# A change to a kernel

A Trainium2 kernel in raw Bass. Each change is traced through the code before it is run; then its result is given, and at the end why.

## The inputs

From the reference program:

~~~python
D_MODEL = 1024
BATCH = 1
SEQ = 512
DEPTH = 1
CHUNK = 64
Q_BLOCK = 128
EPS = 1e-6
D_MIX = D_MODEL
M_HEADS = 4
M_WIDTH = D_MIX // 2
M_HEAD_DIM = M_WIDTH // M_HEADS
CONV_WIDTH = 4
A_HEADS = 4
A_WIDTH = D_MIX - M_WIDTH
A_HEAD_DIM = A_WIDTH // A_HEADS
A_QK_DIM = A_HEAD_DIM // 2
IN_SIZES = (2 * M_WIDTH, M_WIDTH, M_WIDTH, M_HEADS, M_HEADS, A_WIDTH, A_WIDTH, A_WIDTH)
IN_COLS = sum(IN_SIZES)
IN_SPLITS = tuple(int(s) for s in np.cumsum(IN_SIZES)[:-1])
N_GROUPS = 4
EXPERTS_PER_GROUP = 8
N_EXPERTS = N_GROUPS * EXPERTS_PER_GROUP
TOP_K = 2
D_EXPERT = D_MODEL // 2
MOE_BLOCK = 256
PLE_DIM = 256
MIX_WIDTH = D_MODEL
POOL_WIDTH = MIX_WIDTH // 2
POOL_WINDOWS = (2, 4, 8, 16)
N_POOL_GROUPS = len(POOL_WINDOWS)
POOL_GROUP = POOL_WIDTH // N_POOL_GROUPS
HEAD_DIM = 64
ATTN_WIDTH = MIX_WIDTH - POOL_WIDTH
N_Q_HEADS = ATTN_WIDTH // HEAD_DIM
N_KV_HEADS = 2
GQA_GROUP = N_Q_HEADS // N_KV_HEADS
KV_WIDTH = N_KV_HEADS * HEAD_DIM
WINDOW = 128
BLOCK = 128
def setup_inputs(seed=0):
    out = dict(first_inputs(seed))
    for name, value in second_inputs(seed + 1).items():
        if name != "x":
            out[name + "_2"] = value
    return out
def setup_inputs(seed=0):
    import zlib
    import numpy as np
    out = dict(_drawn_inputs(seed))
    spreads = {}
    factors = {'norm1_w': 2.843,
     'b_igate': 64.0,
     'conv_b': 4.494,
     'm_norm_w': 3.349,
     'q_norm_w': 5.755,
     'k_norm_w': 4.75,
     'lambda_q1': 5.272,
     'a_norm_w': 3.881,
     'norm2_w': 3.847,
     'b_group': 6.177,
     'b_expert': 4.472,
     'attn_sinks_2': 200.0,
     'ln1_b_2': 2.889,
     'ln2_b_2': 3.154,
     'b_ple_gate_2': 8.0}
    for name, (base, spread) in spreads.items():
        noise = np.random.default_rng([zlib.crc32(name.encode()), seed]).standard_normal(out[name].shape)
        drawn = base * np.exp(spread * noise) if base else spread * noise
        out[name] = __import__('jax').numpy.asarray(drawn.astype(out[name].dtype))
    for name, factor in factors.items():
        out[name] = (out[name] * factor).astype(out[name].dtype)
    return out
~~~

## The kernel

This version passes the check below. Parts that the changes do not touch are left out, as marked.

~~~python
from contextlib import ExitStack
import numpy as np
import concourse.bass as bass
from concourse import mybir
F32 = mybir.dt.float32
BF16 = mybir.dt.bfloat16
F32R = mybir.dt.float32r
I32 = mybir.dt.int32
ALU = mybir.AluOpType
ACT = mybir.ActivationFunctionType
AX = mybir.AxisListType.X
P = 128
T = 512
D = 1024
TT = T // P
DT = D // P
# ... lines 17 to 30 left out
PER_EXPERT_MAX = -(-T // BLK)
BLOCKS_MAX = 2 * T // BLK + NE
BLOCKS_HELD = BLOCKS_MAX + PER_EXPERT_MAX + 2
NO_ROW = 2 * T
# ... lines 35 to 38 left out
FFT = 4 * D // P
# ... lines 40 to 48 left out
FF_UNITS = [f"{u}{4 * h + n}" for h in range(2) for u in ("up", "down") for n in range(4)]
SPLIT_2 = FF_UNITS + ["gate0", "gate1"]
UNITS_2 = ["q2", "kv2", "pool2", "mix0", "mix1"] + FF_UNITS + ["gate0", "gate1", "ple"]
# ... lines 52 to 66 left out
def build(nc, A, out):
# ... lines 68 to 70 left out
    def sem(name):
        return ctx.enter_context(nc.semaphore(name))
    with ctx:
        base = -(-nc.sbuf_base // 32) * 32
        ring = sb("ring", [P, RING, UNIT])
        X = sb("X", [P, TT, D])
        HT = sb("HT", [P, DT, T])
        M = sb("M", [P, 17920])
        def as_r(name, a, *shape):
            return nc.alloc_sbuf_tensor_at(name, [P] + list(shape), F32R, offset=base + 4 * a)
        HT_AT = RING * UNIT + TT * D
        M_AT = HT_AT + DT * T
        ring_r = [as_r(f"ring_r{s}", s * UNIT, UNIT) for s in range(RING)]
# ... lines 84 to 89 left out
        wrow = sb("wrow", [HEADS, T])
# ... lines 91 to 95 left out
        st = sb("st", [P, 96])
# ... lines 97 to 107 left out
        def m(a, *shape):
            v = M[:, a:a + int(np.prod(shape))]
            if len(shape) == 2:
                v = v.rearrange("p (a b) -> p a b", a=shape[0])
            if len(shape) == 3:
                v = v.rearrange("p (a b c) -> p a b c", a=shape[0], b=shape[1])
            return v
        MV, MO = m(0, TT, 512), m(2048, TT, 512)
        QA, KA, AV = m(4096, HEADS, T), m(6144, HEADS, T), m(8192, TT, 512)
        MIXA = m(10240, HEADS, T)
        JUNK3 = m(12288, D)
        JUNK2 = m(0, 2, D)
# ... lines 120 to 124 left out
        RI, RF, RT, RB, RR, RM, REM = (m(14336 + 512 * k, T)[0:HEADS] for k in range(7))
# ... lines 126 to 131 left out
        QKM = X[:, :, :].rearrange("p t d -> p (t d)").rearrange("p (c t) -> p c t", c=8)
        HN = m(4096, TT, D)
# ... lines 134 to 149 left out
        XG, GAIN2 = m(0, D)[0:BLK], m(8576, D)
        XTS = as_r("XTS", M_AT + 1536, DT, 2, BLK)
# ... lines 152 to 155 left out
        HIDS = as_r("HIDS", M_AT + 14720, 2, FT, BLK)
        GUS = m(15872, 2, 512)
        HI = [as_r(f"hi{u}", a, UNIT) for u, a in enumerate((HT_AT, M_AT + UNIT, M_AT + 2 * UNIT))]
        YG = m(4096, 2, TT, D)
        BM = m(12288, W2_HEADS, 2 * P)
        DISTI = m(14336, 2 * P)
        Q2, K2, V2, U2, DP = m(0, PAIRS, T), m(2048, T), m(2560, TT, P), m(3072, 4, T), m(5120, 4, T)
        MIX2 = m(7168, DT, T)
        PW = m(11264, 2, T)
        SC2 = m(14336, 3, 2 * 2 * P).rearrange("p n (a k) -> p n a k", a=2)
        PT2 = m(15872, 2, 512)
        ATS = [as_r(f"ats{k}", M_AT + 8192 * k, FFT // 2, T) for k in range(2)]
        SQR = m(16384, 2, T)
        split_hi = [ring_r[k] for k in HI_SLOTS]
        HTS = [v[:, :].rearrange("p (k t) -> p k t", k=DT) for v in (ring_r[X_SLOT], HI[0])]
        LNB1, LNG1 = m(0, D), m(16384, D)
        WP2 = m(16896, 4, P)
# ... lines 173 to 182 stand in the diff
        full = [sem(f"bank_full{b}") for b in range(8)]
        empty = [sem(f"bank_empty{b}") for b in range(8)]
        slot_in = [sem(f"slot_in{s}") for s in range(RING)]
        unit_used = sem("unit_used")
        x_in = [sem(f"x_in{t}") for t in range(TT)]
        small_in = sem("small_in")
        wgates_in = sem("wgates_in")
        sink_in = sem("sink_in")
        router_in = sem("router_in")
        gain2_in = sem("gain2_in")
        consts = sem("consts")
        sumsq = sem("sumsq")
        ms_ready = sem("ms_ready")
# ... lines 196 to 241 left out
        yg_in = [sem(f"yg_in{t}") for t in range(TT)]
        x3_ready = sem("x3_ready")
        consts2 = sem("consts2")
        pool_step = sem("pool_step")
        wp_in = sem("wp_in")
        pool_ready = sem("pool_ready")
        nmax2 = sem("nmax2")
        exp2 = sem("exp2")
        pr2_ready = sem("pr2_ready")
        ln_in = sem("ln_in")
        ln_ready = sem("ln_ready")
        gates_read = sem("gates_read")
        x1_hi = sem("x1_hi")
# ... lines 255 to 260 stand in the diff
        ff_w_lo = sem("ff_w_lo")
        sqr_ready = sem("sqr_ready")
        at_hi = sem("at_hi")
        at_ready = sem("at_ready")
        late_in = sem("late_in")
        gate_act = sem("gate_act")
        out_ready = sem("out_ready")
        stored = sem("stored")
        turn, turns_of = {}, [0] * 8
        last_turn = {}
        def open_turn(pe, key, bank):
            turn[key] = (bank, turns_of[bank])
            if turns_of[bank]:
                pe.wait_ge(empty[bank], turns_of[bank])
            turns_of[bank] += 1
            return ps[:, bank, :]
        def fill_turn(ins, key):
            ins.then_inc(full[turn[key][0]], 1)
        def filled(eng, key):
            eng.wait_ge(full[turn[key][0]], turn[key][1] + 1)
            return ps[:, turn[key][0], :]
        def leave(ins, key):
            ins.then_inc(empty[turn[key][0]], 1)
        def left(eng, key):
            eng.wait_ge(empty[turn[key][0]], turn[key][1] + 1)
        place, slot_total = {}, [0] * RING
        for n, u in enumerate(UNITS_1):
# ... lines 288 to 294 left out
        for n, u in enumerate(UNITS_2):
# ... lines 296 to 325 left out
        def root(name, t):
            return ROOTS.index((name, t))
# ... lines 328 to 332 left out
        units_counted = [u for u in FF_UNITS if u[:-1] == "down" and u not in ("down3", "down7")]
# ... lines 334 to 338 left out
        def _(pe):
            def transposes(key, bank, src, n, width=P, idn=None):
                o = open_turn(pe, key, bank)
                idn = ident[:, :] if idn is None else idn
                for c in range(n):
                    ins = pe.transpose(o[:, c * width:(c + 1) * width], src[:, c * P:(c + 1) * P], idn)
                fill_turn(ins, key)
# ... lines 346 to 348 left out
            for t in range(TT):
                pe.wait_ge(xn_ready, t + 1)
                for c in range(2):
                    transposes(("h", t, c), 2 + (2 * t + c) % 4, X[:, t, c * 512:(c + 1) * 512], 4)
            pe.wait_ge(wgates_in, 16)
            o = open_turn(pe, "gates", 6)
# ... lines 355 to 362 left out
            fill_turn(ins, "gates")
            pe.wait_ge(lam_prod, 1)
            o = open_turn(pe, "lam", 7)
            fill_turn(pe.matmul(o[:, 0:2], ones[0:1, :], LAMP[:, 0:2], start=True, stop=True), "lam")
            jobs = [0]
            def project(u, n, key, channel_major, parts=(0, 1), bank=None):
# ... lines 369 to 373 left out
                if 0 in parts:
                    o = open_turn(pe, key, jobs[0] % 2 if bank is None else bank)
                    jobs[0] += 1
                o = ps[:, turn[key][0], :]
                for i, (wp, xp) in enumerate(((0, 0), (1, 0), (0, 1))):
# ... lines 379 to 387 left out
                if 1 in parts:
                    fill_turn(ins, key)
                    last_turn[u] = key
            for n in range(4):
                project("mq", n, ("mq", n), True)
                if n == 0:
                    left(pe, "gates")
                    for g, bank in ((0, 4), (1, 5)):
                        o = open_turn(pe, ("grow", g), bank)
# ... lines 397 to 399 left out
                        fill_turn(ins, ("grow", g))
# ... lines 401 to 403 left out
            o = open_turn(pe, "gcols", 4)
# ... lines 405 to 408 left out
            fill_turn(ins, "gcols")
            def normed_turn(k):
                left(pe, NORMED[k])
                transposes(("T",) + NORMED[k], 6 + k % 2, (ND, NM)[k % 2], HEADS)
            for k, (u, n) in enumerate(NORMED):
# ... lines 414 to 416 left out
            def scores(n):
# ... lines 418 to 420 left out
                if kind == "d":
                    if h == 0:
                        left(pe, ("T", "aq", i))
                        left(pe, ("T", "ak", i))
                    for c, bank in ((0, b0), (1, b1)):
                        r = slice(c * QK, (c + 1) * QK)
                        o = open_turn(pe, ("S", n, c), bank)
                        pe.matmul(o[:, 0:W], QA[r, h, i * P:W], KA[r, h, 0:W], start=True, stop=False)
                        fill_turn(pe.matmul(o[:, i * P:W], identb[:, :], maskk[:, :],
                                            start=False, stop=True), ("S", n, c))
                else:
                    if h == 0 and i:
                        pe.wait_ge(w_ready, i)
                    o = open_turn(pe, ("S", n, 0), b0)
                    pe.matmul(o[:, 0:W], headsel[:, h, :], wrow[:, 0:W], start=True, stop=False)
                    fill_turn(pe.matmul(o[:, i * P:W], identb[:, :], maskc[:, :],
# ... lines 437 to 439 left out
                    o = open_turn(pe, ("S", n, 1), b1)
                    fill_turn(pe.matmul(o[:, 0:W], QKM[:, h, i * P:W], QKM[:, HEADS + h, 0:W],
                                        start=True, stop=True), ("S", n, 1))
            def out_piece(c, t, k0, k1, bank):
                w = unit(pe, f"out{c}").rearrange("p (k c) -> p k c", k=DT)
                key = ("o", c, t)
                if k0 == 0:
# ... lines 447 to 449 left out
                    open_turn(pe, key, bank)
# ... lines 451 to 453 left out
                if k1 == DT:
                    fill_turn(ins, key)
# ... lines 456 to 470 left out
            def outputs(n):
# ... lines 472 to 479 left out
                if h == 0:
                    open_turn(pe, ("O", i, kind), O_BANKS[i % 2])
# ... lines 482 to 485 left out
                if h == HEADS - 1:
                    fill_turn(ins, ("O", i, kind))
# ... lines 488 to 526 left out
            open_turn(pe, "route", 7)
# ... lines 528 to 533 left out
            fill_turn(route(3), "route")
            pe.wait_ge(oh_ready, 1)
            o = open_turn(pe, "rank", 6)
# ... lines 537 to 540 left out
            fill_turn(ins, "rank")
            pe.wait_ge(slots_hot, 1)
            o = open_turn(pe, "slots", 7)
            for j in range(2 * TT):
                ins = pe.matmul(o[0:BLK, 0:BLOCKS_HELD], POS1H[:, j, :], BLKV[:, j, :], start=(j == 0), stop=(j == 2 * TT - 1))
            fill_turn(ins, "slots")
# ... lines 547 to 595 left out
            for t in range(TT):
                pe.wait_ge(x3_ready, t + 1)
                for c in range(2):
                    transposes(("x3", t, c), 2 + (2 * t + c) % 4, X[:, t, c * 512:(c + 1) * 512], 4)
# ... lines 600 to 603 left out
            for n in range(PAIRS):
                o = open_turn(pe, ("q2", n), n % 2)
                for k in range(DT):
                    ins = pe.matmul(o, w[:, k, n * P:(n + 1) * P], HT[:, k, :], start=(k == 0), stop=(k == DT - 1))
                fill_turn(ins, ("q2", n))
            last_turn["q2"] = ("q2", 3)
            w = unit(pe, "kv2")[:, 0:DT * 2 * P].rearrange("p (k c) -> p k c", k=DT)
            o = open_turn(pe, "k2", 0)
            for k in range(DT):
                ins = pe.matmul(o, w[:, k, 0:P], HT[:, k, :], start=(k == 0), stop=(k == DT - 1))
            fill_turn(ins, "k2")
            o = open_turn(pe, "v2", 1)
# ... lines 616 to 619 left out
            fill_turn(ins, "v2")
            last_turn["kv2"] = "v2"
            def pooled(n):
                for q in range(POOL_STEP * n, min(POOL_STEP * (n + 1), 4 * DT)):
# ... lines 624 to 627 left out
                    if k == 0:
                        open_turn(pe, ("u2", c), c % 2)
                    ins = pe.matmul(ps[:, c % 2, :], w[:, k, c * P:(c + 1) * P], HT[:, k, :],
                                    start=(k == 0), stop=(k == DT - 1))
                    if k == DT - 1:
                        fill_turn(ins, ("u2", c))
            last_turn["pool2"] = ("u2", 3)
            def scores2(n):
                i, j = divmod(n, PAIRS)
                lo = P if i == 0 else 0
                for a in range(2):
                    r = slice(a * QK, (a + 1) * QK)
                    o = open_turn(pe, ("S2", n, a), 2 + 2 * (n % 2) + a)
                    fill_turn(pe.matmul(o[:, lo:2 * P], Q2[r, j, i * P:(i + 1) * P],
                                        K2[r, (i - 1) * P + lo:(i + 1) * P], start=True, stop=True),
                              ("S2", n, a))
            def turned2(n):
                i, j = divmod(n, PAIRS)
                pe.wait_ge(pr2_ready, 2 * n + 2)
                o = open_turn(pe, ("PT", n), 6)
# ... lines 648 to 651 left out
                fill_turn(ins, ("PT", n))
            def outputs2(n):
# ... lines 654 to 657 left out
                if j == 0:
                    open_turn(pe, ("O2", i), 7)
# ... lines 660 to 666 left out
                if j == PAIRS - 1:
                    fill_turn(ins, ("O2", i))
# ... lines 669 to 681 left out
            for g in range(4):
                pe.wait_ge(pool_ready, g + 1)
                o = open_turn(pe, ("pw", g), g % 2)
                fill_turn(pe.matmul(o, WP2[:, g, :], DP[:, g, :], start=True, stop=True), ("pw", g))
# ... lines 686 to 688 left out
            for c in range(2):
                w = unit(pe, f"mix{c}").rearrange("p (k c) -> p k c", k=DT)
                for t in range(TT):
                    key = ("o2", c, t)
                    o = open_turn(pe, key, 2 + (c * TT + t) % 4)
# ... lines 694 to 696 left out
                    fill_turn(ins, key)
                last_turn[f"mix{c}"] = key
            for t in range(TT):
                pe.wait_ge(ln_ready, t + 1)
                for c in range(2):
                    transposes(("h1", t, c), 2 + (2 * t + c) % 4, X[:, t, c * 512:(c + 1) * 512], 4)
# ... lines 703 to 705 left out
            for j, u in enumerate(FF_UNITS):
# ... lines 707 to 709 left out
                if u[:-1] == "up":
# ... lines 711 to 713 left out
                    for f in range(4):
                        key = ("up", 4 * n + f)
                        o = open_turn(pe, key, f)
                        for i, (a, b) in enumerate(((0, 0), (1, 0), (0, 1))):
                            for k in range(DT):
                                ins = pe.matmul(o, w[a][:, k, f * P:(f + 1) * P], HTS[b][:, k, :],
                                                start=(i == 0 and k == 0), stop=(i == 2 and k == DT - 1))
                        fill_turn(ins, key)
                    last_turn[u] = key
                    continue
                w = [v.rearrange("p (k c) -> p k c", k=4) for v in w]
                if u == "down4":
                    pe.wait_ge(late_in, 64)
                    for t in range(TT):
                        transposes(("pt", t), 4 + t % 4, PIN[:, t, :], 2)
                if n % 4 == 0:
                    for t in range(TT):
                        for c in range(2):
                            open_turn(pe, ("dn", half_, t, c), 2 * t + c)
# ... lines 733 to 738 stand in the diff
                            ins = pe.matmul(ps[:, 2 * t + c, :], ATS[a][:, 4 * (n % 4) + k, t * P:(t + 1) * P],
                                            w[b][:, k, c * 512:(c + 1) * 512], start=(n % 4 == 0 and i == 0 and k == 0),
                                            stop=(n % 4 == 3 and i == 2 and k == 3))
                    return ins
                for t in range(TT):
                    for c in range(2):
# ... lines 745 to 761 stand in the diff
                pe.wait_ge(ff_w_hi, j + 1)
                pe.wait_ge(ff_w_lo, j + 1)
# ... lines 764 to 771 stand in the diff
                    fill_turn(ins, ("gt", n))
                    o = open_turn(pe, ("pl", n), 4 + n % 4)
                    for k in range(2):
                        ins = pe.matmul(o, PET[:, k, t * P:(t + 1) * P], wl[:, k, c * 512:(c + 1) * 512],
                                        start=(k == 0), stop=(k == 1))
                    fill_turn(ins, ("pl", n))
        @block.sync
        def _(sp):
            W1, W2, RT_ = A["w_in"][0], A["w_in_2"][0], None
            cols_of = {"mq": C_MQ, "mk": C_MK, "mo": C_MO, "aq": C_AQ, "ak": C_AK, "av": C_AV, "mv": C_MV}
            def load(u):
                s = place[u][0]
                dst = ring[:, s, :]
                k8 = dst.rearrange("p (k c) -> p k c", k=DT)
                def put(d, src):
                    sp.dma_start(d, src).then_inc(slot_in[s], 16)
                def columns(w, a, n):
                    return w[:, a:a + n].rearrange("(k p) c -> p k c", p=P)
                if u in cols_of:
                    put(k8, columns(W1, cols_of[u], 512))
                elif u.startswith("out"):
                    put(k8, columns(A["w_out"][0], 512 * int(u[3]), 512))
# ... lines 794 to 813 left out
                elif u == "ple":
                    put(dst[:, 0:2 * D].rearrange("p (k c) -> p k c", k=2),
# ... lines 816 to 837 left out
            for k, nm in enumerate(("lambda_q1", "lambda_k1", "lambda_q2", "lambda_k2")):
# ... lines 839 to 842 left out
            for n, u in enumerate(UNITS_1):
# ... lines 844 to 856 left out
            with sp.Fori(1, NE // 2) as ii:
                for odd in range(2):
                    for k, (s, dst, src) in enumerate(load_expert(2 * ii + odd, odd)):
                        freed(2 * ii + (odd - 2), k)
                        sp.dma_start(dst, src).then_inc(slot_in[s], 16)
            for n, u in enumerate(UNITS_2):
# ... lines 863 to 872 left out
            for n in range(2 * TT):
                c, t = divmod(n, TT)
                sp.wait_ge(out_ready, n + 1)
                sp.dma_start(res[:, t, c * 512:(c + 1) * 512], OUT2[:, t, c * 512:(c + 1) * 512]).then_inc(stored, 16)
            sp.wait_ge(stored, 16 * 2 * TT)
        @block.gpsimd
        def _(pool):
# ... lines 880 to 905 left out
            def roots(names, width):
                for nm in names:
                    r = root(*nm)
# ... lines 909 to 954 left out
            def gather_rows():
                pool.indirect_dma_start(
                    out=XG, out_offset=None, in_=h_rows,
                    in_offset=bass.IndirectOffsetOnAxis(idx[:, 0, 0:1], 0),
                    bounds_check=T - 1, oob_is_err=False).then_inc(rows_in, 16)
# ... lines 960 to 986 left out
            def step(ins, wait=True):
                ins.then_inc(pool_step, 1)
                done[0] += 1
                if wait:
                    pool.wait_ge(pool_step, done[0])
            for g, w in enumerate(POOL_WINDOWS):
                left(pool, ("u2", g))
                src, k, sh = U2[:, g, :], 0, 1
                while sh < w:
                    dst = PW[:, k, :]
                    step(pool.tensor_copy(dst[:, 0:sh], src[:, 0:sh]), False)
                    step(pool.tensor_tensor(dst[:, sh:T], src[:, sh:T], src[:, 0:T - sh], ALU.add))
                    src, k, sh = dst, 1 - k, 2 * sh
                dst = PW[:, k, :]
                step(pool.tensor_tensor(dst[:, 0:w], src[:, 0:w], inv16[:, 0:w], ALU.mult), False)
                step(pool.tensor_scalar(dst[:, w:T], src[:, w:T], 1.0 / w, None, ALU.mult))
# ... lines 1003 to 1013 stand in the diff
            def small(dst, src, s):
                act.dma_start(dst, src).then_inc(s, 16)
            for t in range(TT):
                act.dma_start(X[:, t, :], xt[:, t, :]).then_inc(x_in[t], 16)
            for t in range(TT):
                act.wait_ge(x_in[t], 16)
                if t >= 2:
                    act.wait_ge(sumsq, t - 1)
                act.activation(JUNK2[:, t % 2, :], X[:, t, :], ACT.Square, accum_out=st[:, t:t + 1]).then_inc(sumsq, 1)
            def unit_hi(units, j, before, s_hi):
                if before:
                    used_up(act, before)
                s, loads = place[units[j]]
                act.wait_ge(slot_in[s], loads)
                act.activation(split_hi[j % 2][:, :], ring[:, s, :], ACT.Copy).then_inc(s_hi, 1)
            def hi_1(j, part):
# ... lines 1030 to 1034 left out
                c = slice(part * UNIT // 2, (part + 1) * UNIT // 2)
                act.activation(split_hi[j % 2][:, c], ring[:, place[SPLIT_1[j]][0], c], ACT.Copy).then_inc(w1_hi, 1)
            hi_1(0, 0)
            hi_1(0, 1)
            for t in range(TT):
# ... lines 1040 to 1043 left out
                act.activation(HTS[0][:, :, t * P:(t + 1) * P], HT[:, :, t * P:(t + 1) * P], ACT.Copy).then_inc(x1_hi, 1)
# ... lines 1045 to 1069 left out
            def square_normed(k):
                if k >= 2:
                    act.wait_ge(ms_ready, root(*NORMED[k - 2]) + 1)
                act.activation(SQS[k % 2], filled(act, NORMED[k]), ACT.Square).then_inc(sumsq, 1)
            def normed_out(k):
                u, n = NORMED[k]
                key = ("T", u, n)
                q = filled(act, key).rearrange("p (h t) -> p h t", h=HEADS)
                dst, gain = (QA, R_QN) if u == "aq" else (KA, R_KN)
                leave(act.activation(dst[:, :, n * P:(n + 1) * P], q, ACT.Copy, scale=prm[:, gain:gain + 1]), key)
# ... lines 1080 to 1087 left out
            def exps(n):
                i, h, kind = ITEMS[n]
                W = (i + 1) * P
                if kind == "d":
# ... lines 1092 to 1094 left out
                    for c in range(2):
                        leave(act.activation(EE[:, c, 0:W], filled(act, ("S", n, c))[:, 0:W], ACT.Exp,
                                       bias=st[:, 18 + 8 * (n % 2) + c:19 + 8 * (n % 2) + c], scale=QK ** -0.5,
                                       accum_out=st[:, 20 + 8 * (n % 2) + c:21 + 8 * (n % 2) + c]), ("S", n, c))
# ... lines 1099 to 1105 left out
            def filled_out(q):
                u, t = FILL_1[q]
                dst, func = {"av": (AV, ACT.Copy), "mv": (MV, ACT.Copy), "mo": (MO, ACT.Sigmoid)}[u]
# ... lines 1109 to 1114 left out
            def final_out(i, kind):
# ... lines 1116 to 1118 left out
                leave(act.activation(dst[:, 0:HEADS, i * P:(i + 1) * P], q, ACT.Copy, scale=prm[:, gain:gain + 1]), key)
            def square_x(t):
                if t:
                    act.wait_ge(sumsq, TT + 8 + t)
                act.activation(JUNK3, X[:, t, :], ACT.Square, accum_out=st[:, 4 + t:5 + t]).then_inc(sumsq, 1)
            for n in range(len(ITEMS) + 2):
# ... lines 1125 to 1141 left out
                if 1 <= n <= N_D:
                    key, W = ("AT", n - 1), (ITEMS[n - 1][0] + 1) * P
                    leave(act.activation(ATD[:, 0:W], filled(act, key)[:, 0:W], ACT.Copy), key)
# ... lines 1145 to 1148 left out
                if n == N_D + 4:
                    act.dma_start(GAIN2, A["norm2_w"].to_broadcast([P, D])).then_inc(gain2_in, 16)
# ... lines 1151 to 1154 left out
                if n == len(ITEMS):
                    for t in range(2):
# ... lines 1157 to 1159 left out
                        act.activation(X[:, t, :], HN[:, t, :], ACT.Copy).then_inc(x_kept, 1)
# ... lines 1161 to 1175 left out
            def weights_hi(e, u, half_, odd):
# ... lines 1177 to 1179 left out
                c = slice(half_ * UNIT // 2, (half_ + 1) * UNIT // 2)
                act.activation(HI[u][:, c], ring[:, s, c], ACT.Copy).then_inc(w_hi, 1)
            def rows_hi(g):
                act.wait_ge(xt_full, g + 1)
                act.activation(XTS[:, :, 0, :], ps[:, 6, :].rearrange("p (k b) -> p k b", k=DT), ACT.Copy).then_inc(xt_hi, 1)
            def block_act(e, g, odd, last, ahead):
                def gate_or_up(u):
                    act.wait_ge((gate_full, up_full)[u], g + 1)
                    act.activation(GUS[:, u, :].rearrange("r (f p) -> r f p", f=FT),
                                   ps[:, u, :].rearrange("r (p f) -> r f p", f=FT), ACT.Copy).then_inc(gu_out, 1)
# ... lines 1190 to 1197 left out
                act.activation(HIDS[:, 0, :, :], HIDG, ACT.Copy).then_inc(hid_hi, 1)
# ... lines 1199 to 1204 left out
                for c in range(2):
                    act.wait_ge(y_full, g * 2 + (c + 1))
                    act.activation(YB[:, c, :], ps[0:BLK, 4 + c, :], ACT.Copy).then_inc(y_left, 1)
# ... lines 1208 to 1224 left out
            for t in range(TT):
                for k in range(2):
                    act.dma_start(YG[:, k, t, :], results[k * T + t * P:k * T + (t + 1) * P, :]).then_inc(yg_in[t], 16)
            for t in range(TT):
                leave(act.activation(HT[:, 0:4, t * P:(t + 1) * P],
                                     filled(act, ("x3", t, 0)).rearrange("p (k t) -> p k t", k=4), ACT.Copy), ("x3", t, 0))
            act.dma_start(WP2, A["w_pool_2"][0].rearrange("g c d -> c g d")).then_inc(wp_in, 16)
            for n in range(PAIRS):
                leave(act.activation(Q2[:, n, :], filled(act, ("q2", n)), ACT.Copy), ("q2", n))
            leave(act.activation(K2, filled(act, "k2"), ACT.Copy), "k2")
            leave(act.activation(V2, filled(act, "v2").rearrange("p (t d) -> p t d", t=TT), ACT.Copy), "v2")
            def pt_out(n):
# ... lines 1237 to 1239 left out
                leave(act.activation(dst, src, ACT.Copy), ("PT", n))
            for n in range(19):
                if n < 16:
# ... lines 1243 to 1245 left out
                    for a in range(2):
                        act.activation(SC2[:, n % 3, a, lo:], SC2[:, n % 3, a, lo:], ACT.Exp,
                                       bias=st[:, b + 2 + a:b + 3 + a], accum_out=st[:, b + 4 + a:b + 5 + a]).then_inc(exp2, 1)
                    act.activation(st[:, b + 6:b + 8], st[:, b + 6:b + 8], ACT.Exp).then_inc(exp2, 1)
                if 2 <= n <= 17:
                    pt_out(n - 2)
                for c in range(4):
                    if n == (DT * c + DT - 1) // POOL_STEP + 1:
                        leave(act.activation(U2[:, c, :], filled(act, ("u2", c)), ACT.Copy), ("u2", c))
                if n >= 6 and (n - 6) % 4 == 0:
                    i = (n - 6) // 4
                    leave(act.activation(MIX2[:, 4:8, i * P:(i + 1) * P],
                                         filled(act, ("O2", i)).rearrange("p (j q) -> p j q", j=PAIRS), ACT.Copy), ("O2", i))
            act.dma_start(LNB1, A["ln1_b_2"].to_broadcast([P, D])).then_inc(ln_in, 16)
            for g in range(4):
                leave(act.activation(MIX2[:, g, :], filled(act, ("pw", g)), ACT.Copy, scale=prm[:, R_PS + g:R_PS + g + 1]), ("pw", g))
            act.dma_start(LNG1, A["ln1_g_2"].to_broadcast([P, D])).then_inc(ln_in, 16)
            def ff_unit_hi(j):
                unit_hi(SPLIT_2, j, FF_UNITS[j - 2] if j >= 2 else f"mix{j}", ff_w_hi)
            ff_unit_hi(0)
            for t in range(TT):
                for c in range(2):
                    act.activation(HTS[0][:, 4 * c:4 * c + 4, t * P:(t + 1) * P],
                                   filled(act, ("h1", t, c)).rearrange("p (k t) -> p k t", k=4), ACT.Copy).then_inc(h1_hi, 1)
            for j, u in enumerate(FF_UNITS):
                ff_unit_hi(j + 1)
                if u[:-1] == "up":
                    for f in range(4 * int(u[-1]), 4 * int(u[-1]) + 4):
                        if f >= 2:
                            act.wait_ge(at_ready, f - 1)
                        leave(act.activation(SQR[:, f % 2, :], filled(act, ("up", f)), ACT.Relu), ("up", f))
                        act.wait_ge(sqr_ready, f + 1)
                        act.activation(ATS[0][:, f % 16, :], SQR[:, f % 2, :], ACT.Copy).then_inc(at_hi, 1)
                if u == "up7":
                    for dst, nm in ((LNG2, "ln2_g_2"), (LNB2, "ln2_b_2"), (BG, "b_ple_gate_2")):
                        act.dma_start(dst, A[nm].to_broadcast([P, D])).then_inc(late_in, 16)
                    act.dma_start(PIN, A["p_2"][0, 0].rearrange("(t p) c -> p t c", p=P)).then_inc(late_in, 16)
                    act.wait_ge(at_ready, FFT)
                    for t in range(TT):
                        leave(act.activation(PET[:, :, t * P:(t + 1) * P],
                                             filled(act, ("pt", t))[:, 0:2 * P].rearrange("p (k t) -> p k t", k=2), ACT.Copy), ("pt", t))
            for t in range(TT):
                for c in range(2):
# ... lines 1289 to 1297 stand in the diff
        @block.vector
        def _(vec):
            steps = [0]
            def step(ins):
                ins.then_inc(dve_step, 1)
                steps[0] += 1
                vec.wait_ge(dve_step, steps[0])
            def mean_square(r, src, n, width=1, eps=EPS):
                vec.tensor_scalar(msv[:, r, 0:width], src, 1.0 / n, eps, ALU.mult, ALU.add).then_inc(ms_ready, 1)
            def rooted(r):
                vec.wait_ge(root_done, r + 1)
                return rsv[:, r, :]
            vec.wait_ge(consts, N_CONSTS)
            step(vec.reciprocal(inv16[:, :], inv16[:, :]))
            def ms1(t):
                vec.wait_ge(sumsq, t + 1)
                mean_square(t, st[:, t:t + 1], D)
            ms1(0)
            for t in range(TT):
                if t + 1 < TT:
                    ms1(t + 1)
                vec.tensor_scalar(X[:, t, :], X[:, t, :], rooted(t)[:, 0:1], None, ALU.mult).then_inc(xn_ready, 1)
# ... lines 1320 to 1334 left out
            def unit_lo(units, j, s_hi, s_lo):
                s = place[units[j]][0]
                vec.wait_ge(s_hi, j + 1)
                vec.tensor_tensor(ring_r[s][:, :], ring[:, s, :], split_hi[j % 2][:, :].bitcast(F32),
                                  ALU.subtract).then_inc(s_lo, 1)
            def lo_1(j, part):
                s = place[SPLIT_1[j]][0]
                c = slice(part * UNIT // 2, (part + 1) * UNIT // 2)
                vec.wait_ge(w1_hi, 2 * j + part + 1)
                vec.tensor_tensor(ring_r[s][:, c], ring[:, s, c], split_hi[j % 2][:, c].bitcast(F32),
                                  ALU.subtract).then_inc(w1_lo, 1)
            lo_1(0, 0)
            lo_1(0, 1)
            for t in range(TT):
                vec.wait_ge(x1_hi, t + 1)
                a = (slice(None), slice(None), slice(t * P, (t + 1) * P))
                vec.tensor_tensor(HTS[1][a], HT[a], HTS[0][a].bitcast(F32), ALU.subtract).then_inc(x1_lo, 1)
            leave(vec.tensor_copy(GTOK, filled(vec, "gates")[:, 0:TT * 8].rearrange("p (t g) -> p t g", t=TT)), "gates")
            left(vec, "lam")
            step(vec.tensor_tensor(lamc[:, 3:4], lamc[:, 1:2], lamc[:, 0:1], ALU.subtract))
# ... lines 1355 to 1357 left out
            def conv(c):
# ... lines 1359 to 1364 left out
                for s in (1, 2, 3):
                    ins = vec.scalar_tensor_tensor(out=e[:, s:T], in0=p[:, 0:T - s], scalar=w[3 - s], in1=e[:, s:T],
# ... lines 1367 to 1376 left out
            step(vec.scalar_tensor_tensor(out=RF, in0=RF, scalar=0.0, in1=RT, op0=ALU.min, op1=ALU.subtract))
            for j in range(TT):
                s = slice(j * P, (j + 1) * P)
                step(vec.tensor_tensor_scan(RB[:, s], ones[0:HEADS, :], RF[:, s], 0.0, ALU.mult, ALU.add))
            step(vec.tensor_copy(rg[:, 8:8 + TT], RB[:, P - 1:T:P]))
            step(vec.tensor_tensor(wrow[:, :], RI, RB, ALU.subtract))
            step(vec.memset(rg[:, 2:6], 0.0))
            for i in range(TT):
                s = slice(i * P, (i + 1) * P)
# ... lines 1386 to 1405 left out
            for k, nm in enumerate(NORMED):
                vec.wait_ge(sumsq, TT + k + 1)
                p = filled(vec, nm).rearrange("p (g d) -> p g d", g=8)
                step(vec.tensor_reduce(st[:, 8:16], SQS[k % 2].rearrange("p (g d) -> p g d", g=8), AX, ALU.add))
                mean_square(root(*nm), st[:, 8:16], QK, 8)
                if k >= 2:
                    filled(vec, ("T",) + NORMED[k - 2])
                r = rooted(root(*nm)).unsqueeze(2).to_broadcast([P, 8, QK])
# ... lines 1414 to 1419 left out
            def maximum(n):
# ... lines 1421 to 1424 left out
                step(vec.tensor_reduce(st[:, b:b + 2], ps[:, b0:b0 + 2, 0:W], AX, ALU.max))
                vec.tensor_scalar(st[:, b + 2:b + 4], st[:, b:b + 2], -QK ** -0.5, None, ALU.mult).then_inc(nmax_ready, 1)
# ... lines 1427 to 1430 left out
            def decayed(n):
# ... lines 1432 to 1439 left out
                leave(vec.tensor_tensor_reduce(AM[n % 2][:, 0:W], filled(vec, ("S", n, 1))[:, 0:W], DD[:, 0:W], HD ** -0.5, 0.0,
                                               ALU.mult, ALU.add, st[:, d:d + 1]), ("S", n, 1))
            def mixed(n):
# ... lines 1443 to 1446 left out
                step(vec.reciprocal(st[:, b + 6:b + 8], st[:, b + 4:b + 6]))
                vec.tensor_scalar(EE[:, 0, 0:W], EE[:, 0, 0:W], st[:, b + 6:b + 7], None, ALU.mult).then_inc(dve_step, 1)
                steps[0] += 1
                step(vec.tensor_tensor(st[:, 81:82], st[:, b + 7:b + 8], lamc[:, 2:3], ALU.mult))
                if n >= 2:
                    filled(vec, ("AT", n - 2))
                vec.scalar_tensor_tensor(out=AD[n % 2][:, 0:W], in0=EE[:, 1, 0:W], scalar=st[:, 81:82], in1=EE[:, 0, 0:W],
# ... lines 1454 to 1459 left out
            def mean_final(i, kind):
                vec.wait_ge(fin_d_sq if kind == "d" else fin_m_sq, i + 1)
                step(vec.tensor_reduce(st[:, 84:88], heads_of(SQD if kind == "d" else SQM), AX, ALU.add))
                mean_square(root("f" + kind, i), st[:, 84:88], HD, HEADS)
            def final_root(i, kind):
                return rooted(root("f" + kind, i))[:, 0:HEADS].unsqueeze(2).to_broadcast([P, HEADS, HD])
# ... lines 1466 to 1470 left out
            def gated_m(i):
                d = 64 + 4 * (i % 2)
                step(vec.scalar_tensor_tensor(out=st[:, 72:76], in0=st[:, d:d + 4], scalar=-1.0, in1=st[:, d:d + 4],
                                              op0=ALU.mult, op1=ALU.max))
                step(vec.tensor_tensor(st[:, 72:76], st[:, 72:76], cols[:, 1, i, :], ALU.max))
                step(vec.reciprocal(st[:, 76:80], st[:, 72:76]))
                r = st[:, 76:80].unsqueeze(2).to_broadcast([P, HEADS, HD])
# ... lines 1478 to 1486 left out
            def residual(c, t):
                vec.wait_ge(x_in[t], 32)
                s = slice(c * 512, (c + 1) * 512)
                dst = HN if t < 2 else X
                leave(vec.tensor_tensor(dst[:, t, s], HN[:, t, s], filled(vec, ("o", c, t)), ALU.add), ("o", c, t))
            def ms2(t):
                vec.wait_ge(sumsq, TT + 8 + t + 1)
                mean_square(root("n2", t), st[:, 4 + t:5 + t], D)
            def normed_rows(t):
                vec.scalar_tensor_tensor(out=HN[:, t, :].rearrange("r (k p) -> r k p", k=DT),
                                         in0=X[:, t, :].rearrange("r (p k) -> r k p", k=DT),
                                         scalar=rooted(root("n2", t))[:, 0:1],
# ... lines 1499 to 1560 left out
            vec.tensor_tensor(D4, LG[:, :, 0:NG], over(RS[:, 0, :].unsqueeze(2), TT, NG), ALU.subtract).then_inc(r_dve, 1)
# ... lines 1562 to 1571 left out
            for k, oh in enumerate((OH1, OH2)):
# ... lines 1573 to 1581 left out
            vec.tensor_tensor(DM, RS[:, 3, :], RS[:, 2, :], ALU.subtract).then_inc(r_dve, 1)
# ... lines 1583 to 1598 left out
            step(vec.tensor_tensor(BEF, BEF, NB, ALU.subtract))
            step(vec.tensor_scalar(NB, BEF, float(BLK), None, ALU.mult))
            step(vec.tensor_tensor(RANK[:, 0:TT, :], RANK[:, 0:TT, :], over(NB.unsqueeze(1), TT, NE), ALU.add))
            for k, o in enumerate((O1F, O2F)):
# ... lines 1603 to 1614 left out
            step(vec.tensor_scalar(HALF2, ROWF, float(T), -float(T), ALU.is_ge, ALU.mult))
# ... lines 1616 to 1618 left out
            def weights_lo(e, u, odd, half_):
                s = expert_slots(odd)[u]
                c = slice(half_ * UNIT // 2, (half_ + 1) * UNIT // 2)
                vec.wait_ge(w_hi, e * 6 + (2 * u + half_ + 1))
                vec.tensor_tensor(ring_r[s][:, c], ring[:, s, c], HI[u][:, c].bitcast(F32),
                                  ALU.subtract).then_inc(w_lo, 1)
            def rows_lo(g):
                vec.wait_ge(xt_hi, g + 1)
                vec.tensor_tensor(XTS[:, :, 1, :], ps[:, 6, :].rearrange("p (k b) -> p k b", k=DT),
                                  XTS[:, :, 0, :].bitcast(F32), ALU.subtract).then_inc(xt_lo, 1)
            def block_vec(e, g, odd, last, ahead):
# ... lines 1630 to 1636 left out
                vec.tensor_tensor(HIDS[:, 1, :, :], HIDG, HIDS[:, 0, :, :].bitcast(F32), ALU.subtract).then_inc(hid_ready, 1)
# ... lines 1638 to 1650 left out
            for t in range(TT):
                vec.wait_ge(yg_in[t], 32)
                step(vec.scalar_tensor_tensor(out=X[:, t, :], in0=YG[:, 0, t, :], scalar=wts[:, 0, t:t + 1], in1=X[:, t, :],
                                              op0=ALU.mult, op1=ALU.add))
                vec.scalar_tensor_tensor(out=X[:, t, :], in0=YG[:, 1, t, :], scalar=wts[:, 1, t:t + 1], in1=X[:, t, :],
# ... lines 1656 to 1661 left out
            def biased(n):
# ... lines 1663 to 1673 left out
                step(vec.tensor_reduce(st[:, b:b + 2], SC2[:, n % 3, :, lo:], AX, ALU.max))
                step(vec.tensor_tensor(st[:, b:b + 2], st[:, b:b + 2], snk, ALU.max))
                step(vec.tensor_scalar(st[:, b + 2:b + 4], st[:, b:b + 2], -1.0, None, ALU.mult))
                vec.tensor_tensor(st[:, b + 6:b + 8], snk, st[:, b:b + 2], ALU.subtract).then_inc(nmax2, 1)
            def probabilities(n):
                lo, b = (P if n < PAIRS else 0), 32 + 8 * (n % 3)
                vec.wait_ge(exp2, 3 * n + 3)
                step(vec.tensor_tensor(st[:, b + 4:b + 6], st[:, b + 4:b + 6], st[:, b + 6:b + 8], ALU.add))
                step(vec.reciprocal(st[:, b + 4:b + 6], st[:, b + 4:b + 6]))
                for a in range(2):
                    vec.tensor_scalar(SC2[:, n % 3, a, lo:], SC2[:, n % 3, a, lo:], st[:, b + 4 + a:b + 5 + a], None,
# ... lines 1685 to 1688 left out
                if n:
                    probabilities(n - 1)
            def residual(c, t, key, scale=ALPHA):
                s = slice(c * 512, (c + 1) * 512)
                leave(vec.scalar_tensor_tensor(out=X[:, t, s], in0=X[:, t, s], scalar=scale, in1=filled(vec, key),
                                               op0=ALU.mult, op1=ALU.add), key)
            def ln_stats(name, t, key):
                b = 48 + 2 * t
                for c in range(2):
                    left(vec, ("o2", c, t) if key == "o2" else ("dn", 1, t, c))
                for c in range(2):
                    step(vec.bn_stats(bn[:, c, :], X[:, t, c * 512:(c + 1) * 512]))
                step(vec.bn_aggr(st[:, b:b + 2], bn[:, :, :].rearrange("p a b -> p (a b)")))
# ... lines 1702 to 1711 stand in the diff
                if c == 1:
                    ff_unit_lo(0)
                for t in range(TT):
                    residual(c, t, ("o2", c, t))
                    if c == 1:
                        ln_stats("l1", t, "o2")
            vec.wait_ge(ln_in, 32)
            for t in range(TT):
                ln_apply("l1", t, LNG1, LNB1)
            for t in range(TT):
                for c in range(2):
                    vec.wait_ge(h1_hi, 2 * t + c + 1)
                    a = (slice(None), slice(4 * c, 4 * c + 4), slice(t * P, (t + 1) * P))
                    leave(vec.tensor_tensor(HTS[1][a], filled(vec, ("h1", t, c)).rearrange("p (k t) -> p k t", k=4),
                                            HTS[0][a].bitcast(F32), ALU.subtract), ("h1", t, c))
            for j, u in enumerate(FF_UNITS):
                ff_unit_lo(j + 1)
                n = int(u[-1])
                if u[:-1] == "up":
                    for f in range(4 * n, 4 * n + 4):
                        left(vec, ("up", f))
                        vec.tensor_tensor(SQR[:, f % 2, :], SQR[:, f % 2, :], SQR[:, f % 2, :],
                                          ALU.mult).then_inc(sqr_ready, 1)
                        vec.wait_ge(at_hi, f + 1)
                        vec.tensor_tensor(ATS[1][:, f % 16, :], SQR[:, f % 2, :],
                                          ATS[0][:, f % 16, :].bitcast(F32), ALU.subtract).then_inc(at_ready, 1)
                elif u == "down3":
                    for t in range(TT):
# ... lines 1740 to 1751 stand in the diff
                    vec.wait_ge(out_ready, n - 1)
                leave(vec.tensor_tensor(GT[:, n % 2, :], filled(vec, ("gt", n)), BG[:, c * 512:(c + 1) * 512], ALU.add), ("gt", n))
            ff_unit_lo(len(FF_UNITS) + 1)
            gate_in_(0)
            for n in range(2 * TT):
                c, t = divmod(n, TT)
                s = slice(c * 512, (c + 1) * 512)
                if n + 1 < 2 * TT:
                    gate_in_(n + 1)
                vec.wait_ge(gate_act, n + 1)
                leave(vec.tensor_tensor(GT[:, n % 2, :], GT[:, n % 2, :], filled(vec, ("pl", n)), ALU.mult), ("pl", n))
                left(vec, ("pl", n))
                vec.tensor_tensor(OUT2[:, t, s], GT[:, n % 2, :], X[:, t, s], ALU.add).then_inc(out_ready, 1)
_OUT = (1, T, D)
# ... lines 1766 to 1778 left out
~~~

## The check

Each version is built for the chip and then run in the instruction-level simulator with its race detector on. The run must end, and the outputs must be finite and agree with the reference within bounds. A version can fail by a data race, a semaphore race, a deadlock, NaN or inf, wrong values, a read of memory that it has not written, or a refusal by the build. The simulator fills memory that was never written with NaN and refuses most reads of bytes that still belong to an earlier tile. The race detector takes semaphore waits and drains, with what follows from them, as order. Queue order serves between TensorE's matmuls and transposes, except in the row-tile case below; on another engine it does not order a compute instruction's write after an earlier compute instruction's read, whatever the distance. It also counts as data races, when nothing orders them, two engines on one PSUM bank and 32-partition quadrant, reads included; two matmuls from different row tiles of one tiling mode into one bank and quadrant; and two Pool instructions in which different Q7 cores both read or both write the same 16 partitions, the cores being counted from each operand's start partition. A wait on an engine's compute instruction covers its earlier compute instructions. Most reads of SBUF or PSUM bytes last written under another tensor's name are refused, padding included.

## Change 1, to the kernel above

~~~diff
--- before.py
+++ after.py
@@ -173,10 +173,9 @@
         LNG2, LNB2, BG = (HT[:, 2 * k:2 * k + 2, :].rearrange("p a b -> p (a b)") for k in range(3))
         PIN = HT[:, 6:8, :].rearrange("p a b -> p (a b)").rearrange("p (t c) -> p t c", t=TT)
         PET = m(16384, 2, T)
-        H5 = m(12288, DT, T)
-        H5S = [as_r(f"h5s{k}", M_AT + a, DT, T) for k, a in enumerate((0, 12288))]
+        H5S = [as_r(f"h5s{k}", M_AT + a, DT, T) for k, a in enumerate((0, 8192))]
         GT = m(4096, 2, 512)
-        OUT2 = m(8192, TT, D)
+        OUT2 = m(12288, TT, D)
         ps = ctx.enter_context(nc.psum_tensor("ps", [P, 8, 512], F32))
         h_rows = nc.dram_tensor("h_rows", [T, D], F32, kind="Internal").ap()
         results = nc.dram_tensor("results", [NO_ROW, D], F32, kind="Internal").ap()
@@ -255,6 +254,7 @@
         x1_lo = sem("x1_lo")
         w1_hi = sem("w1_hi")
         w1_lo = sem("w1_lo")
+        h5_hi = sem("h5_hi")
         h5_lo = sem("h5_lo")
         h1_hi = sem("h1_hi")
         ff_w_hi = sem("ff_w_hi")
@@ -733,6 +733,10 @@
                     pe.wait_ge(at_ready, 16 * half_ + 16)
                 pe.wait_ge(ff_w_hi, j + 1)
                 pe.wait_ge(ff_w_lo, j + 1)
+                def turn_ln2(t):
+                    pe.wait_ge(ln_ready, TT + t + 1)
+                    for c in range(2):
+                        transposes(("h5", t, c), 2 * t + c, X[:, t, c * 512:(c + 1) * 512], 4)
                 def products(t, c):
                     for i, (a, b) in enumerate(((0, 0), (1, 0), (0, 1))):
                         for k in range(4):
@@ -745,17 +749,14 @@
                         ins = products(t, c)
                         if n % 4 == 3:
                             fill_turn(ins, ("dn", half_, t, c))
+                    if n == 7 and t >= 2:
+                        turn_ln2(t - 2)
                 if n % 4 == 3:
                     last_turn[u] = ("dn", half_, TT - 1, 1)
                 else:
                     ins.then_inc(unit_used, 1)
             for t in range(TT):
-                pe.wait_ge(ln_ready, TT + t + 1)
-                for c in range(2):
-                    transposes(("h5", t, c), 2 * t + c, X[:, t, c * 512:(c + 1) * 512], 4)
-            for t in range(TT):
                 left(pe, ("pt", t))
-            pe.wait_ge(h5_lo, 2 * TT)
             wl = unit(pe, "ple")[:, 0:2 * D].rearrange("p (k c) -> p k c", k=2)
             for c in range(2):
                 j = SPLIT_2.index(f"gate{c}")
@@ -764,8 +765,14 @@
                 w = [v[:, :].rearrange("p (k c) -> p k c", k=DT) for v in (split_hi[j % 2], ring_r[place[f"gate{c}"][0]])]
                 for t in range(TT):
                     n = c * TT + t
+                    if c == 0:
+                        if 1 <= t < TT - 1:
+                            turn_ln2(t + 1)
+                        pe.wait_ge(h5_hi, 2 * t + 2)
                     o = open_turn(pe, ("gt", n), n % 4)
                     for i, (a, b) in enumerate(((0, 0), (0, 1), (1, 0))):
+                        if c == 0 and a == 1:
+                            pe.wait_ge(h5_lo, 2 * t + 2)
                         for k in range(DT):
                             ins = pe.matmul(o, H5S[a][:, k, t * P:(t + 1) * P], w[b][:, k, :],
                                             start=(i == 0 and k == 0), stop=(i == 2 and k == DT - 1))
@@ -1003,11 +1010,6 @@
                 pool.tensor_tensor(DP[:, g, :], dst, U2[:, g, :], ALU.subtract).then_inc(pool_ready, 1)
                 pool.wait_ge(pool_ready, g + 1)
             roots([("l1", t) for t in range(TT)] + [("l2", t) for t in range(TT)], 1)
-            for t in range(TT):
-                for c in range(2):
-                    left(pool, ("h5", t, c))
-                    a = (slice(None), slice(4 * c, 4 * c + 4), slice(t * P, (t + 1) * P))
-                    pool.tensor_tensor(H5S[1][a], H5[a], H5S[0][a].bitcast(F32), ALU.subtract).then_inc(h5_lo, 1)
         @block.scalar
         def _(act):
             xt = A["x"][0].rearrange("(t p) c -> p t c", p=P)
@@ -1289,9 +1291,9 @@
                     key = ("h5", t, c)
                     a = (slice(None), slice(4 * c, 4 * c + 4), slice(t * P, (t + 1) * P))
                     o = filled(act, key).rearrange("p (k t) -> p k t", k=4)
-                    act.activation(H5[a], o, ACT.Copy)
-                    leave(act.activation(H5S[0][a], o, ACT.Copy), key)
-            ff_unit_hi(len(FF_UNITS) + 1)
+                    act.activation(H5S[0][a], o, ACT.Copy).then_inc(h5_hi, 1)
+                if t == 1:
+                    ff_unit_hi(len(FF_UNITS) + 1)
             for n in range(2 * TT):
                 left(act, ("gt", n))
                 act.activation(GT[:, n % 2, :], GT[:, n % 2, :], ACT.Sigmoid).then_inc(gate_act, 1)
@@ -1702,10 +1704,10 @@
                 mean_square(root(name, t), st[:, b + 1:b + 2], 1, 1, LN_EPS)
             def ln_apply(name, t, g, b_):
                 b = 48 + 2 * t
-                step(vec.tensor_scalar(X[:, t, :], X[:, t, :], st[:, b:b + 1], rooted(root(name, t))[:, 0:1],
-                                       ALU.subtract, ALU.mult))
-                step(vec.tensor_tensor(X[:, t, :], X[:, t, :], g, ALU.mult))
-                vec.tensor_tensor(X[:, t, :], X[:, t, :], b_, ALU.add).then_inc(ln_ready, 1)
+                step(vec.scalar_tensor_tensor(out=X[:, t, :], in0=X[:, t, :], scalar=st[:, b:b + 1], in1=g,
+                                              op0=ALU.subtract, op1=ALU.mult))
+                vec.scalar_tensor_tensor(out=X[:, t, :], in0=X[:, t, :], scalar=rooted(root(name, t))[:, 0:1], in1=b_,
+                                         op0=ALU.mult, op1=ALU.add).then_inc(ln_ready, 1)
             def ff_unit_lo(j):
                 unit_lo(SPLIT_2, j, ff_w_hi, ff_w_lo)
             for c in range(2):
@@ -1740,12 +1742,23 @@
                         for c in range(2):
                             residual(c, t, ("dn", 0, t, c))
             vec.wait_ge(late_in, 64)
+            def h5_rest(t):
+                for c in range(2):
+                    vec.wait_ge(h5_hi, 2 * t + c + 1)
+                    a = (slice(None), slice(4 * c, 4 * c + 4), slice(t * P, (t + 1) * P))
+                    ins = vec.tensor_tensor(H5S[1][a], filled(vec, ("h5", t, c)).rearrange("p (k t) -> p k t", k=4),
+                                            H5S[0][a].bitcast(F32), ALU.subtract)
+                    leave(ins, ("h5", t, c))
+                    ins.then_inc(h5_lo, 1)
             for t in range(TT):
                 for c in range(2):
                     left(vec, ("dn", 0, t, c))
                     residual(c, t, ("dn", 1, t, c), 1.0)
                 ln_stats("l2", t, "dn")
                 ln_apply("l2", t, LNG2, LNB2)
+                if t:
+                    h5_rest(t - 1)
+            h5_rest(TT - 1)
             def gate_in_(n):
                 c, t = divmod(n, TT)
                 if n >= 2:
~~~

### Trace

1. The diff, hunk by hunk.
   - Layout: `H5` goes; `H5S[1]` moves from M 12288 to M 8192; `OUT2` moves from M 8192 to M 12288.
   - Semaphores: `h5_hi` is new.
   - TensorE, down units: `turn_ln2(t)` waits `ln_ready` and transposes X tile t into banks 2t and 2t+1. In down7 it runs after the products of t = 2 and t = 3. The old transposes and the wait `h5_lo, 2 * TT` leave.
   - TensorE, gates: `turn_ln2(t + 1)` at c = 0, t = 1 and 2; waits on `h5_hi` and, inside the products, `h5_lo`.
   - GpSimd: the low-part loop leaves.
   - ScalarE: one write to `H5S[0]` per (t, c), incrementing `h5_hi`; `ff_unit_hi(17)` moves to t = 1.
   - VectorE: `ln_apply` becomes two `scalar_tensor_tensor`; `h5_rest(t)` reads the h5 banks, writes `H5S[1]`, increments `empty` and `h5_lo`.

2. Layout in floats of M. `H5S[0]` is 0–4095, `GT` 4096–5119, `H5S[1]` 8192–12287, `OUT2` 12288–16383, `PET` 16384–17407; these are disjoint. `ATS[0]` is 0–8191 and `ATS[1]` 8192–16383. Does an early `H5S` write hit operands that down7 still reads? With n = 7, `4 * (n % 4) + k` gives rows 12–15, that is 6144–8191 and 14336–16383. `H5S` stays clear of both. Units down4 to down6 read the lower rows earlier on TensorE, and ScalarE's `filled(act, key)` waits on a later TensorE instruction, which covers them. `OUT2` does cover 14336–16383, but it is written only after the gate products fill. No clash. Each `H5S` name is written whole for tile t before TensorE reads it: `h5_hi` at 2t + 2, then `h5_lo` at 2t + 2.

3. `ln_apply`: (X − mean)·g, then ·root + b, which is the same algebra. Each instruction has two fp32 SBUF tensors and a [P, 1] scalar, legal on VectorE. The first is closed by `step`, and the second waits through `rooted`. `ln_ready` still rises once per tile. X is not written again before its transpose.

4. PSUM sharing in the h5 banks. ScalarE reads bank 2t + c after `full`; VectorE reads it after `vec.wait_ge(h5_hi, 2 * t + c + 1)`. The reads are therefore ordered, and `leave` by VectorE carries ScalarE's read with it. One `leave` per h5 turn remains, as before. `leave(ins, ...)` followed by `ins.then_inc(h5_lo, 1)` puts two increments on one instruction; the Trainium skill does not say whether that is limited, so it stays a small uncertainty.

5. down7, first trips. After products (0..2, c), `turn_ln2(0)` waits `ln_ready` at TT + 1 and opens banks 0 and 1. Their last turns are `("dn", 1, 0, c)`, left by `residual(c, 0, ...)`. VectorE reaches `ln_apply` of t = 0 from products already filled. Then products t = 3 run, and `turn_ln2(1)` opens banks 2 and 3, left by VectorE's t = 1 residual. VectorE's t = 1 trip ends in `h5_rest(0)`, needing `h5_hi` 1 and 2, which ScalarE gives from tile 0. This stretch moves.

6. ScalarE at t = 1 calls `ff_unit_hi(17)`, whose predecessor is `FF_UNITS[15]`, down7. The body of `used_up` is left out, but `last_turn["down7"]` is `("dn", 1, 3, 1)`. If it needs that turn left, VectorE must reach its t = 3 residual. Before it come `h5_rest(0)` and `h5_rest(1)`, needing `h5_hi` up to 4, all given before ScalarE's wait. This closes under either reading (filled or left).

7. Gate loop on TensorE, c = 0, t = 0, n = 0. No `turn_ln2` runs. `h5_hi` at 2 is given. `open_turn(("gt", 0), 0)` needs h5(0, 0) left, done by `h5_rest(0)`. `h5_lo` at 2 is reached by the same call. Then `open_turn(pe, ("pl", n), 4 + n % 4)` opens bank 4. Its preceding turn is `("dn", 1, 2, 0)`, left by VectorE's t = 2 residual. The pl0 product is issued and filled.

8. c = 0, t = 1. `turn_ln2(2)` runs: `ln_ready` at TT + 3 comes from VectorE's t = 2 `ln_apply`. Then `transposes(("h5", 2, 0), 4, ...)` opens bank 2·2 + 0 = 4. Question: whose turn precedes it there? TensorE's code order on bank 4 is now dn(1, 2, 0), pl0, h5(2, 0). `open_turn` waits `empty[bank]` at `turns_of[bank]`, a count that includes pl0.

9. Who leaves pl0? Only `leave(vec.tensor_tensor(GT[:, n % 2, :], GT[:, n % 2, :], filled(vec, ("pl", n)), ALU.mult), ("pl", n))`, in VectorE's final loop at n = 0. That loop stands after `h5_rest(TT - 1)`. Can VectorE get there? In its t = 3 trip it calls `h5_rest(2)`, which waits `h5_hi` at 5. The fifth increment is ScalarE's write for tile t = 2, c = 0, behind `filled(act, ("h5", 2, 0))`. That fill comes from the transposes TensorE has not issued, because it waits for pl0 to be left.

10. The cycle: TensorE at h5(2, 0) waits for `empty[4]` from VectorE's pl0; VectorE at `h5_rest(2)` waits for `h5_hi` from ScalarE; ScalarE waits for `full[4]` from TensorE. Does another increment of `empty[4]` make up the count? Every bank 4 turn has its one `leave`, and pl0's is the only one missing; pl4 comes later still. Before the change all h5 transposes preceded any pl turn, so the count did not cross this way. Bank 5 is sound: h5(2, 1) is opened at t = 1 before pl1. Banks 6 and 7 are likewise opened at t = 2 before pl2 and pl3. Only pl0 goes ahead of its bank's h5 turn.

11. Removed waits: the dropped `h5_lo, 2 * TT` is replaced per tile by waits at 2t + 2, and c = 1 comes after all of them on TensorE. `h5_hi` and `h5_lo` each have one incrementing engine, so no semaphore race is seen.

12. Weighing: layout, PSUM order and arithmetic hold on the printed lines. The bank 4 cycle is met on every schedule, since it rests on program order within each engine and one semaphore count. The double increment on one instruction is only a slight chance of an earlier refusal. The forecast is a hang at TensorE's transposes of tile 2 in the first gate pass.

Verdict before the run: it deadlocks (chance of passing: 3 in 100).

### Result

The version was refused by the build.

~~~text
AssertionError: I-9395: 2 semaphore updates (bank_empty0, h5_lo) on one instruction; bass accepts 1. The compiler would reject h5_lo. Put h5_lo on a later instruction.
  line 1789, in kernel: build(nc, args, out)
  line 1300, in build: @block.vector
  line 1760, in _: h5_rest(t - 1)
  line 1752, in h5_rest: ins.then_inc(h5_lo, 1)
~~~

## Why change 1 failed

Another version passed the same check. Against the failing version:

~~~diff
--- before.py
+++ after.py
@@ -255,7 +255,6 @@
         w1_hi = sem("w1_hi")
         w1_lo = sem("w1_lo")
         h5_hi = sem("h5_hi")
-        h5_lo = sem("h5_lo")
         h1_hi = sem("h1_hi")
         ff_w_hi = sem("ff_w_hi")
         ff_w_lo = sem("ff_w_lo")
@@ -772,16 +771,18 @@
                     o = open_turn(pe, ("gt", n), n % 4)
                     for i, (a, b) in enumerate(((0, 0), (0, 1), (1, 0))):
                         if c == 0 and a == 1:
-                            pe.wait_ge(h5_lo, 2 * t + 2)
+                            left(pe, ("h5", t, 0))
+                            left(pe, ("h5", t, 1))
                         for k in range(DT):
                             ins = pe.matmul(o, H5S[a][:, k, t * P:(t + 1) * P], w[b][:, k, :],
                                             start=(i == 0 and k == 0), stop=(i == 2 and k == DT - 1))
                     fill_turn(ins, ("gt", n))
-                    o = open_turn(pe, ("pl", n), 4 + n % 4)
-                    for k in range(2):
-                        ins = pe.matmul(o, PET[:, k, t * P:(t + 1) * P], wl[:, k, c * 512:(c + 1) * 512],
-                                        start=(k == 0), stop=(k == 1))
-                    fill_turn(ins, ("pl", n))
+                    for q in range(TT) if n == TT - 1 else (t,) if c else ():
+                        o = open_turn(pe, ("pl", c * TT + q), 4 + q)
+                        for k in range(2):
+                            ins = pe.matmul(o, PET[:, k, q * P:(q + 1) * P], wl[:, k, c * 512:(c + 1) * 512],
+                                            start=(k == 0), stop=(k == 1))
+                        fill_turn(ins, ("pl", c * TT + q))
         @block.sync
         def _(sp):
             W1, W2, RT_ = A["w_in"][0], A["w_in_2"][0], None
@@ -1746,10 +1747,8 @@
                 for c in range(2):
                     vec.wait_ge(h5_hi, 2 * t + c + 1)
                     a = (slice(None), slice(4 * c, 4 * c + 4), slice(t * P, (t + 1) * P))
-                    ins = vec.tensor_tensor(H5S[1][a], filled(vec, ("h5", t, c)).rearrange("p (k t) -> p k t", k=4),
-                                            H5S[0][a].bitcast(F32), ALU.subtract)
-                    leave(ins, ("h5", t, c))
-                    ins.then_inc(h5_lo, 1)
+                    leave(vec.tensor_tensor(H5S[1][a], filled(vec, ("h5", t, c)).rearrange("p (k t) -> p k t", k=4),
+                                            H5S[0][a].bitcast(F32), ALU.subtract), ("h5", t, c))
             for t in range(TT):
                 for c in range(2):
                     left(vec, ("dn", 0, t, c))
~~~

In `h5_rest`, one VectorE subtraction is kept as `ins` and given two semaphore updates. `leave(ins, ("h5", t, c))` runs `ins.then_inc(empty[turn[key][0]], 1)`, and `ins.then_inc(h5_lo, 1)` follows.

The first call made is `h5_rest(t - 1)` at t = 1, so key ("h5", 0, 0), bank 2·0 + 0 = 0. The first update is therefore on `bank_empty0` and the second on `h5_lo`, the pair the message names. The deciding rule is the message's: "bass accepts 1".

The repair deletes `h5_lo = sem("h5_lo")` and leaves only the `leave` on the subtraction. TensorE's `pe.wait_ge(h5_lo, 2 * t + 2)` becomes `left(pe, ("h5", t, 0))` and `left(pe, ("h5", t, 1))`. These wait for the increments that the same subtractions make, so the order is kept: this is a cure, not a silencing.

The hunk that changes those waits also moves the `("pl", n)` turns of c = 0 behind the gate product of n = 3, by `for q in range(TT) if n == TT - 1 else (t,) if c else ():`. That answers a different fault, a wait cycle on bank 4, which the build never reached (not run).

On a chip. The build refuses this version, so no program exists and nothing reaches a chip.

The trace in hindsight. Step 4 went wrong. It saw that `leave(ins, ...)` followed by `ins.then_inc(h5_lo, 1)` "puts two increments on one instruction", then left it as "a small uncertainty", and step 12 ranked it "a slight chance". The refusal came at the first such instruction, before any wait could run.

The printed code pointed to the limit. The old ScalarE lines wrote `H5` and `H5S[0]` with one `leave`. The old Pool subtraction carried only `then_inc(h5_lo, 1)`. Every other printed compute instruction carries at most one update, through a helper such as `leave` or by one `then_inc`; at the end of VectorE's loop `left(vec, ("pl", n))` waits on the `empty` count. This pattern hinted at the limit without stating it.

Steps 8 to 10 describe a cycle that the printed lines support: `("pl", 0)` opens bank 4 before `("h5", 2, 0)`, and its `leave` stands after `h5_rest(TT - 1)`. It is not run. The passing version does not have it, since its c = 0 `pl` turns open at n = 3, after every h5 turn.

To carry over. When a change adds a semaphore to an instruction that already frees a bank through a helper such as `leave`, expand the helper and count the updates: this builder accepts one on a compute instruction, and refuses before any deadlock can be met.
